# A change to a kernel

A Trainium2 kernel in raw Bass. Each change is traced through the code before it is run; then its result is given, and at the end why.

## The inputs

From the reference program:

~~~python
D_MODEL = 1024
BATCH = 1
SEQ = 256
DEPTH = 1
GRID_W = 64
D_MIX = D_MODEL
D_CONV = D_MIX // 2
D_ATTN = D_MIX - D_CONV
HEAD_DIM = 64
N_HEADS = D_ATTN // HEAD_DIM
CONV_WIDTH = 31
NA_ROWS = 8
NA_COLS = 16
D_FF = -(-8 * D_MODEL // (3 * 256)) * 256
D_IN = 2 * D_CONV + 3 * D_ATTN
EPS = 1e-6
DEPTH_2 = 2
CHUNK = 64
ATTN_WIDTH = D_MODEL // 2
ATTN_HEADS = ATTN_WIDTH // HEAD_DIM
ROPE_DIM = HEAD_DIM // 4
ROPE_THETA = 500000.0
IDX_HEADS = 4
IDX_DIM = 64
IDX_SCALE = (IDX_DIM ** -0.5) * (IDX_HEADS ** -0.5)
TOPK_MAX = 256
QBLOCK = 64
CONV_WIDTH_2 = D_MODEL // 2
CONV_GROUPS = 8
CONV_K = 3
N_BRANCH = 2
MLP_HIDDEN = 4 * D_MODEL
PROJ_SIZES = (ATTN_WIDTH, ATTN_WIDTH, ATTN_WIDTH, IDX_HEADS * IDX_DIM, IDX_DIM, IDX_HEADS,
              CONV_WIDTH_2, CONV_WIDTH_2, CONV_WIDTH_2, N_BRANCH * D_MODEL)
IN_COLS = sum(PROJ_SIZES)
_drawn_inputs = setup_inputs
def setup_inputs(seed=0):
    out = dict(first_inputs(seed))
    for name, value in second_inputs(seed + 1).items():
        if name != "x":
            out[name + "_2"] = value
    return out
def setup_inputs(seed=0):
    import zlib
    import numpy as np
    out = dict(_drawn_inputs(seed))
    spreads = {}
    factors = {'q_norm_g': 5.871,
     'k_norm_g': 7.095,
     'conv_ln_g': 2.86,
     'conv_ln_b': 3.057,
     'norm_final_2': 23.686,
     'rpb': 7.03,
     'norm2_g': 4.217,
     'norm_mix_2': 3.178,
     'norm_mlp_2': 9.408}
    for name, (base, spread) in spreads.items():
        noise = np.random.default_rng([zlib.crc32(name.encode()), seed]).standard_normal(out[name].shape)
        drawn = base * np.exp(spread * noise) if base else spread * noise
        out[name] = __import__('jax').numpy.asarray(drawn.astype(out[name].dtype))
    for name, factor in factors.items():
        out[name] = (out[name] * factor).astype(out[name].dtype)
    return out
~~~

## The kernel

This version passes the check below. Parts that the changes do not touch are left out, as marked.

~~~python
from contextlib import ExitStack, contextmanager
import numpy as np
import concourse.bass as bass
from concourse import mybir
F32 = mybir.dt.float32
F32R = mybir.dt.float32r
ALU = mybir.AluOpType
ACT = mybir.ActivationFunctionType
AX_X = mybir.AxisListType.X
P = 128
D = 1024
T = 256
NT = T // P
KD = D // P
HEADS, DH = 8, 64
DA = HEADS * DH
KA = DA // P
GRID_W, NA_ROWS, NA_COLS = 64, 8, 16
GRID_ROWS = T // GRID_W
TAPS = 31
# ... lines 21 to 38 left out
COLS = 256
UNIT = 2048
# ... lines 41 to 54 left out
G_N1, G_N2, G_DWB, G_LNG, G_LNB, G_QG, G_KG, G_LAYER = 0, 8, 16, 20, 24, 28, 29, 30
LG_MIX, LG_MLP, LG_CONV, LG_N = 0, 8, 16, 28
G_N = G_LAYER + LAYERS * LG_N
# ... lines 58 to 63 left out
SHIFTS = 4
SHIFT_CH = P // SHIFTS
TAP_SETS = (TAPS + SHIFTS - 1) // SHIFTS
SHIFTED = SHIFTS * (TAP_SETS - 1) + T
GROUPS = KA * SHIFTS
HALF_GROUPS = GROUPS // 2
DVE_SETS = 4
# ... lines 71 to 74 left out
class Unit:
# ... lines 76 to 79 left out
    def upto(self, back=0):
        return self.st - back + 1 + RING * self.turns
class Chain:
    def __init__(self, eng, sem):
        self.eng, self.sem, self.n, self.run = eng, sem, 0, 0
# ... lines 85 to 99 left out
def build(nc, d):
# ... lines 101 to 115 left out
    with ExitStack() as ctx:
        def sb(name, shape, dt=F32):
            return ctx.enter_context(nc.sbuf_tensor(name, shape, dt))
        def sem(name):
            return ctx.enter_context(nc.semaphore(name))
# ... lines 121 to 125 left out
        uhl = sb("uhl", [P, KD, 2 * T], F32R)
# ... lines 127 to 131 left out
        vtok = sb("vtok", [P, NT, DA])
        qT = sb("qT", [P, KA, T])
        kT = sb("kT", [P, KA, T])
# ... lines 135 to 139 left out
        ident = sb("ident", [P, P])
        ones = sb("ones", [P, P])
        grow = sb("grow", [P, P])
        krow = sb("krow", [TAP_SETS * GROUPS, P])
        gcol = sb("gcol", [P, G_N])
        kx = sb("kx", [P, TAP_SETS * GROUPS])
# ... lines 146 to 156 left out
        rnb = sb("rnb", [P, T])
# ... lines 158 to 166 left out
        uhi, ulo = uhl[:, :, 0:T], uhl[:, :, T:2 * T]
# ... lines 168 to 184 left out
        crow = qtok[0:DVE_SETS * SHIFTS * KA, 0, 0:P]
        rq = itmp[:, 2, 0:16]
        kcol = itmp[:, 1, 0:DVE_SETS * SHIFTS * KA]
        kst = [v.rearrange("p a b -> p (a b)").rearrange("p (g r m) -> p g r m", g=TAP_SETS, r=2)
# ... lines 189 to 191 left out
        acc = [ctx.enter_context(nc.psum_tensor(f"acc{i}", [P, 512], F32)) for i in range(4)]
        wide = [ctx.enter_context(nc.psum_tensor(f"wide{i}", [P, 2, 512], F32)) for i in range(2)]
        col = [wide[i // 2][:, i % 2, :] for i in range(4)]
        S_BANK, T_BANK, O_BANK = (acc[0], acc[1]), acc[2], acc[3]
        MU, VAR, CONV_BANK = col[1], col[2], (acc[2], acc[3], col[2], col[0])
        landed = [sem(f"landed{i}") for i in range(RING)]
        w_hi = sem("w_hi")
# ... lines 199 to 204 stand in the diff
        par_in = sem("par_in")
        rope_in = sem("rope_in")
        skew_in = sem("skew_in")
        shift_out = sem("shift_out")
        bias_in = sem("bias_in")
        gfin_in = sem("gfin_in")
        out_done = sem("out_done")
# ... lines 212 to 216 left out
        x_new = sem("x_new")
        sq_done = sem("sq_done")
        sd_done = sem("sd_done")
        u_ps = sem("u_ps")
        u_hi = sem("u_hi")
        u_lo = sem("u_lo")
        evac = sem("evac")
        fevac = sem("fevac")
# ... lines 225 to 229 left out
        glu = sem("glu")
# ... lines 231 to 247 left out
        kx_ps = sem("kx_ps")
        kx_sb = sem("kx_sb")
        conv_dve = sem("conv_dve")
        kst_ok = sem("kst_ok")
        sig = sem("sig")
        shift_in = sem("shift_in")
# ... lines 254 to 292 left out
        def whi_v(u, n=COLS):
            return whi[:, u.buf, :].rearrange("p (k n) -> p k n", n=n)
        def wlo_v(u, n=COLS):
            return wlo[:, u.buf, :].rearrange("p (k n) -> p k n", n=n)
# ... lines 297 to 300 left out
        def a_unit(j, turns=0):
            return Unit(j, turns)
        def l_unit(l, j, turns=0):
            return Unit(A_UNITS + j, L_UNITS // RING * l + turns)
        def rotate(eng, link, v, nh, tmp):
            x1, x2 = v[:, :, :, 0:ROPE_HALF], v[:, :, :, ROPE_HALF:2 * ROPE_HALF]
            cos = rope[:, :, 0:ROPE_HALF].unsqueeze(2).broadcast_to([P, NT, nh, ROPE_HALF])
            sin = rope[:, :, ROPE_HALF:2 * ROPE_HALF].unsqueeze(2).broadcast_to([P, NT, nh, ROPE_HALF])
            x1c, x2s, x2c, x1s = (tmp[:, r, 0:NT * nh * ROPE_HALF].rearrange("p (t h r) -> p t h r", t=NT, h=nh)
                                  for r in range(4))
            eng.tensor_tensor(x1c, x1, cos, ALU.mult)
            eng.tensor_tensor(x2s, x2, sin, ALU.mult)
            eng.tensor_tensor(x2c, x2, cos, ALU.mult)
            link(eng.tensor_tensor(x1s, x1, sin, ALU.mult))
            eng.tensor_tensor(x1, x1c, x2s, ALU.subtract)
            return eng.tensor_tensor(x2, x2c, x1s, ALU.add)
        def quarter_count(k, i):
            return 4 * k + i - 3
        def turned(k, i, c):
            return 8 * k + 2 * i + c // 2 + 1
        def quarter_bank(i, c, layer):
# ... lines 322 to 327 stand in the diff
            return chunk_count(k, 1 + 2 * (f // 4), f % 4)
        def bias(t, h):
            first = bias_run[:, h, (GRID_ROWS - 2 - 2 * t) * RPB_COLS:(GRID_ROWS - 2 - 2 * t) * RPB_COLS + 1]
            return bass.AP(tensor=first.tensor, offset=first.offset, ap=[first.ap[0], [RPB_COLS, GRID_ROWS], [1, GRID_W]])
        def mid(buf, s):
            return buf[:, 2 * s:2 * s + 2, :]
        def first_block(a):
            return isinstance(a, int) and a == 0
# ... lines 336 to 338 left out
        def t_bank(a, h):
            return (acc[2], col[3])[h % 2] if first_block(a) else T_BANK
# ... lines 341 to 344 left out
        def _(sp):
            def load(u, src, size=UNIT, free=...):
                free = u if free is ... else free
                if free is not None and not (isinstance(u.turns, int) and u.st < RING):
                    sp.wait_ge(w_lo, free.upto(RING))
                dst = raw[:, u.slot, 0:size].rearrange("p (k n) -> p k n", n=src.shape[-1])
                sp.dma_start(dst, src).then_inc(landed[u.slot], 16)
            for h in range(2):
                cs = slice(h * 512, h * 512 + 512)
                sp.dma_start(x[:, :, cs], d["x"][0].rearrange("(t p) n -> p t n", p=P)[:, :, cs]).then_inc(x_in[h], 16)
            first = w_in[:, :, A_COLS[0]:A_COLS[0] + COLS]
            into = raw[:, 0, :].rearrange("p (k n) -> p k n", n=COLS)
            sp.dma_start(into[:, 0:KD // 2, :], first[:, 0:KD // 2, :]).then_inc(half_in, 16)
            sp.dma_start(into[:, KD // 2:KD, :], first[:, KD // 2:KD, :]).then_inc(landed[0], 16)
            def shift_store(half):
                sp.wait_ge(glu, half + 1)
# ... lines 361 to 363 left out
            def shift(half):
# ... lines 365 to 367 left out
                for s in range(SHIFTS):
                    for c in range(2):
                        src = bass.AP(tensor=d["skew"].tensor, offset=scratch[half].offset + c * half_cu + s,
                                      ap=[[rows_cu, SHIFT_CH], [SHIFT_CH * rows_cu, SHIFTS], [1, SHIFTED]])
                        sp.dma_start(shifted[SHIFT_CH * s:SHIFT_CH * s + SHIFT_CH, SHIFTS * c:SHIFTS * c + SHIFTS, :], src)\
                            .then_inc(shift_in, 16)
# ... lines 374 to 376 left out
            for j in range(1, A_OUT):
# ... lines 378 to 382 left out
                if j == 1:
                    for s in range(SHIFTS):
                        n = (TAPS - s + SHIFTS - 1) // SHIFTS
                        sp.dma_start(krow[0:GROUPS * n, SHIFT_CH * s:SHIFT_CH * s + SHIFT_CH], taps_of(s, n)).then_inc(taps_in, 16)
                    sp.dma_start(crow, d["params"][G_N:G_N + DVE_SETS * SHIFTS * KA, :]).then_inc(taps_in, 16)
# ... lines 388 to 440 left out
            sp.wait_ge(w_lo, A_UNITS + LAYERS * L_UNITS - 2)
            sp.dma_start(gfin, d["norm_final_2"].partition_broadcast(P)).then_inc(gfin_in, 16)
            for t in range(NT):
                for h, ready in ((1, fin), (0, fin_act)):
                    sp.wait_ge(ready, t + 1)
                    cs = slice(h * 512, h * 512 + 512)
                    sp.dma_start(d["out"][0, t * P:(t + 1) * P, cs], xnt[:, t, cs]).then_inc(out_done, 16)
            sp.wait_ge(out_done, 2 * 16 * NT)
        @block.tensor
        def _(pe):
            def mm3(out, l_hi, l_lo, r_hi, r_lo, start, stop):
                pe.matmul(out, l_hi, r_hi, start=start, stop=False)
                pe.matmul(out, l_hi, r_lo, start=False, stop=False)
                return pe.matmul(out, l_lo, r_hi, start=False, stop=stop)
            def token_half(u, h, banks, n=DA, k=None, between=None):
                wh, wl = (w[:, u.buf, 0:KD // 2 * n].rearrange("p (k n) -> p k n", n=n) for w in (whi, wlo))
                pe.wait_ge(w_hi, u.upto())
                for t in range(NT):
                    for f in range(4):
                        tok = slice(t * P, t * P + P)
                        if k is not None:
                            pe.wait_ge(u_lo, chunk_count(k, 2 * h + t, f))
# ... lines 463 to 466 left out
                pe.wait_ge(w_lo, u.upto())
                for t in range(NT):
                    for f in range(4):
                        mm = pe.matmul(banks[t][:, 0:n], uhi[:, 4 * h + f, t * P:t * P + P], wl[:, f, :],
                                       start=False, stop=h == 1 and f == 3)
                mm.then_inc(used, 1)
            def col_features(u, bank, hi_in, lo_in, kc=KD, between=None):
                for c in range(COLS // P):
                    for k in range(kc):
                        cs = slice(c * P, c * P + P)
                        mm = mm3(bank[:, c * T:c * T + T], whi_v(u)[:, k, cs], wlo_v(u)[:, k, cs],
                                 hi_in[:, k, :], lo_in[:, k, :], k == 0, k == kc - 1)
                    if c == 0 and between:
                        between()
                mm.then_inc(used, 1)
            def wide_high(u, n, c, f):
                pe.matmul(col[2 * n + c][:], whi_v(u)[:, f, c * P:c * P + P], uhl[:, f, :], start=f == 0, stop=False)
            def wide_low(u, n):
                pe.wait_ge(w_lo, u.upto())
                for c in range(COLS // P):
                    for f in range(KD):
                        mm = pe.matmul(col[2 * n + c][:, 0:T], wlo_v(u)[:, f, c * P:c * P + P], uhl[:, f, 0:T],
                                       start=False, stop=f == KD - 1)
                mm.then_inc(used, 1)
            def wide_features(u, n, between=None):
                pe.wait_ge(w_hi, u.upto())
                for c in range(COLS // P):
                    for f in range(KD):
                        wide_high(u, n, c, f)
                    if c == 0 and between:
                        between()
                wide_low(u, n)
            def wide_features_after(k, u, n):
                pe.wait_ge(w_hi, u.upto())
                for h in range(2):
                    for c in range(COLS // P):
                        for f in range(4 * h, 4 * h + 4):
                            if c == 0:
                                pe.wait_ge(u_lo, feature_count(k, f))
                            wide_high(u, n, c, f)
# ... lines 507 to 525 stand in the diff
                    if h == 1 and between:
                        between()
                    for c in range(2):
                        tok = slice(t * P, t * P + P)
                        cs = slice(h * 512, h * 512 + 512)
                        mm = mm3(acc[2 * t + h][:], hi_in[:, c, tok], lo_in[:, c, tok],
                                 whi_v(u, D)[:, c, cs], wlo_v(u, D)[:, c, cs], start and c == 0, stop and c == 1)
                return mm
            def rows(u, hi_in, lo_in, start, stop):
                rows_half(u, 0, hi_in, lo_in, start, stop)
# ... lines 536 to 545 stand in the diff
                        pe.wait_ge(u_lo, chunk_count(k, i - 2, 3))
                    tr = pe.transpose(quarter_bank(i, c, layer), x[:, t, f * P:f * P + P], ident[:])
                    if c % 2:
                        tr.then_inc(u_ps, 1)
            def last_rows(parts, k=None, ready=None, layer=False):
                for i, (t, h) in enumerate(QUARTERS):
                    tok, cs = slice(t * P, t * P + P), slice(h * 512, h * 512 + 512)
                    for n, (u, hi_in, lo_in) in enumerate(parts):
                        if i == 0 and ready:
                            ready(n)
                        for c in range(2):
                            mm = mm3(acc[2 * t + h][:], hi_in[:, c, tok], lo_in[:, c, tok],
                                     whi_v(u, D)[:, c, cs], wlo_v(u, D)[:, c, cs], False, n == len(parts) - 1 and c == 1)
                        if i == 3:
                            mm.then_inc(used, 1)
                    if i < 3:
                        mm.then_inc(acc_ok, 1)
                    if k is not None and i in (1, 2):
                        turn_quarter(k, i - 1, layer)
                if k is not None:
                    turn_quarter(k, 2, layer)
            def spread_rn(bank, count):
                pe.wait_ge(diag_ok, count)
                for t in range(NT):
                    mm = pe.matmul(bank[:, t * P:t * P + P], ones[:], diag[:, t, :], start=True, stop=True)
                mm.then_inc(rb_ps, 1)
            def keep_warm(n, bank=col[0]):
                for _ in range(n):
                    pe.matmul(bank[:], zeros[:, 0:P], zeros[:], start=True, stop=True)
            def parameter_transposes():
                pe.wait_ge(par_in, 16)
# ... lines 577 to 585 stand in the diff
                    for c in range(2):
                        for t in range(NT):
                            f = 2 * b + c
                            tr = pe.transpose(bank[:, c * T + t * P:c * T + t * P + P], tok[:, t, f * P:f * P + P], ident[:])
                    tr.then_inc(qk_ps, 1)
            def score_pair(a, p):
                pe.wait_ge(qk_T, 4 * a + 4)
                if p >= 1:
                    pe.wait_ge(s_max, HEADS * a + 2 * p)
                for t in range(NT):
                    n = keys(a, t)
                    for e in range(2):
                        off = DH * e
                        mm = pe.matmul(S_BANK[e][:, t * T:t * T + n], qT[off:off + DH, p, t * P:t * P + P],
                                       kT[off:off + DH, p, 0:n], start=True, stop=not first_block(a))
                        if t == NT - 1 and not first_block(a):
                            mm.then_inc(s_ps, 1)
                    for e in range(2 if first_block(a) else 0):
                        mm = pe.matmul(S_BANK[e][:, t * T:t * T + n], ident16[:], wmask[:].rearrange("p r c -> p (r c)"),
                                       start=False, stop=True)
                        if t == NT - 1:
                            mm.then_inc(s_ps, 1)
            def turn_probs(a, h):
# ... lines 609 to 614 left out
                for kt in range(NT):
                    for t in range(NT):
                        if kt * P >= keys(a, t):
                            continue
                        tr = pe.transpose(t_bank(a, h)[:, kt * T + t * P:kt * T + t * P + P],
                                          expo[h % 4][:, t, kt * P:kt * P + P], ident[:])
                tr.then_inc(p_ps, 1)
            def value_pair(a, p):
# ... lines 623 to 625 left out
                for kt in range(NT):
                    t0 = 0 if kt * P < keys(a, 0) else P
                    for e in range(2):
                        off, h = DH * e, 2 * p + e
                        mm = pe.matmul(O_BANK[off:off + DH, t0:T], vtok[:, kt, h * DH:h * DH + DH],
                                       prob[:, e, kt * T + t0:kt * T + T], start=kt == 0, stop=kt == NT - 1)
                        if kt == NT - 1:
                            mm.then_inc(o_ps, 1)
# ... lines 634 to 646 stand in the diff
            def convolve(c):
                first = DVE_SETS if c < 2 else 0
                for g in range(first, TAP_SETS):
                    for q in range(SHIFTS):
                        mm = pe.matmul(CONV_BANK[c][SHIFT_CH * q:SHIFT_CH * q + SHIFT_CH, 0:T], kst[2 * (c % 2) + q // 2][:, g, q % 2, :],
                                       shifted[:, SHIFTS * (c % 2) + q, SHIFTS * g:SHIFTS * g + T], start=g == first, stop=g == TAP_SETS - 1)
# ... lines 653 to 662 stand in the diff
                    pe.wait_ge(kx_sb, 2)
# ... lines 664 to 690 stand in the diff
            for p in range(HEADS // 2):
                if p + 1 < HEADS // 2:
                    score_pair(0, p + 1)
                pe.wait_ge(evac, A_TOKENS - 1 if p == 0 else A_TOKENS)
                if p == 0:
                    pe.wait_ge(kst_ok, 2)
                    pe.wait_ge(shift_in, 2 * 16 * 2 * SHIFTS)
                else:
                    value_pair(0, p - 1)
                if p < 2:
                    convolve(2 + p)
                    turn_probs(0, 2 * p)
                elif p == 2:
                    pe.wait_ge(conv_sb, KA)
                    for c in range(KA):
                        mm = pe.matmul(MU[:, 0:T], ones[:], y[:, c, :], start=c == 0, stop=c == KA - 1)
                    mm.then_inc(ln_mu, 1)
                    turn_probs(0, 2 * p)
                turn_probs(0, 2 * p + 1)
                if p == 2:
                    pe.wait_ge(w_lo, a_unit(A_OUT).upto())
# ... lines 712 to 715 left out
            for c in range(KA):
                mm = pe.matmul(VAR[:, 0:T], ones[:], lnsq[:, c, :], start=c == 0, stop=c == KA - 1)
            mm.then_inc(ln_var, 1)
            value_pair(0, HEADS // 2 - 1)
            first_rows(1, lambda: pe.wait_ge(o_lo, HEADS // 2)).then_inc(used, 1)
            u, r = a_unit(A_OUT + 1), A_OUT_ROWS[1]
            pe.wait_ge(w_lo, u.upto())
            rows(u, mhi[:, 2 * r:2 * r + 2, :], mlo[:, 2 * r:2 * r + 2, :], False, False)
            def conv_rows(i):
                pe.wait_ge(w_lo, a_unit(A_OUT + 2 + i).upto())
# ... lines 726 to 731 left out
            def ff_block(q, turns, start):
# ... lines 733 to 739 left out
                pe.wait_ge(w_lo, down.upto())
# ... lines 741 to 747 left out
            pe.wait_ge(w_lo, a_unit(A_UNITS - 1).upto())
            pe.wait_ge(ff_lo, FF_BLOCKS)
            last_rows([(a_unit(A_UNITS - 1), mid(mhi, 0), mid(mlo, 0))], 2, layer=True)
            for l in range(LAYERS):
                k = 2 + 2 * l
                for j in range(L_CONV):
# ... lines 754 to 756 left out
                    if j >= 10:
                        pe.wait_ge(fevac, A_FEATURES + L_FEAT * l + j - 9)
# ... lines 759 to 767 left out
                    if j == 3:
# ... lines 769 to 773 left out
                        for t in range(NT):
                            tr = pe.transpose(acc[1][:, t * P:t * P + P], iktok[:, t, :], ident[:])
                        tr.then_inc(idx_ps, 1)
                    if j == 4:
                        pe.wait_ge(idx_T, 2 * l + 2)
                        pe.wait_ge(rb_sb, 3 + l)
                        for h in range(IDX_HEADS):
                            off = 64 * (h % 2)
                            for t in range(NT):
                                mm = pe.matmul(acc[h][:, t * T:t * T + T], iqT[off:off + 64, h // 2, t * P:t * P + P],
# ... lines 784 to 839 left out
                pe.wait_ge(w_lo, l_unit(l, L_UNITS - 1).upto())
# ... lines 841 to 844 left out
        def _(act):
            chain = Chain(act, act_chain)
            def split(u, size=UNIT):
                act.wait_ge(landed[u.slot], u.landed)
                if not (isinstance(u.turns, int) and u.st < SPLIT):
                    act.wait_ge(used, u.upto(SPLIT))
                act.activation(whi[:, u.buf, 0:size], raw[:, u.slot, 0:size], ACT.Copy).then_inc(w_hi, 1)
            def raw_hi(k, gain, at, middle=None, layer=False):
                for i, (t, h) in enumerate(QUARTERS):
                    if i == 2 and middle:
                        middle()
                    for c in range(4):
                        f = 4 * h + c
                        if c % 2 == 0:
                            act.wait_ge(u_ps, turned(k, i, c))
                        act.activation(uhi[:, f, t * P:t * P + P], quarter_bank(i, c, layer), ACT.Copy,
                                       scale=gain[:, at + f:at + f + 1]).then_inc(u_hi, 1)
            def squares(k):
                if isinstance(k, int) and k == 0:
                    for h in range(2):
                        act.wait_ge(x_in[h], 16)
                else:
                    act.wait_ge(x_new, quarter_count(k, 3))
# ... lines 868 to 870 left out
            def deviations(k):
                act.wait_ge(sq_done, NT * k + NT)
                act.activation(sd[:, 0:NT], ss[:, 0:NT], ACT.Sqrt, bias=eps[:, 0:1], scale=1.0 / D).then_inc(sd_done, 1)
            def spread_rn(bank, count):
                act.wait_ge(rb_ps, count)
                act.activation(rnb[:], bank[:, 0:T], ACT.Copy).then_inc(rb_sb, 1)
# ... lines 877 to 881 left out
            def copy_probs(a, h):
# ... lines 883 to 885 left out
                if first_block(a):
                    act.activation(prob[:, h % 2, :], t_bank(a, h)[:], ACT.Copy).then_inc(p_T, 1)
                else:
                    act.activation(prob[:, h % 2, 0:T], T_BANK[:, 0:T], ACT.Copy)
                    act.activation(prob[:, h % 2, T + P:2 * T], T_BANK[:, T + P:2 * T], ACT.Copy).then_inc(p_T, 1)
            def o_split(a, p):
                act.wait_ge(o_ps, HEADS * a + 2 * p + 2)
                act.activation(mhi[:, KA + p, :], O_BANK[:, 0:T], ACT.Copy).then_inc(o_hi, 1)
            def evacuate_tokens(u, n, dst):
                act.wait_ge(used, u.upto())
                for t in range(NT):
                    out = act.activation(dst[:, t, :], col[2 * (n % 2) + t][:], ACT.Copy, scale=rn[:, t:t + 1])
                out.then_inc(evac, 1)
            def copy_turned(a, n, dst, gain=1.0):
                for b in range(2):
                    act.wait_ge(qk_ps, 4 * a + 2 * n + b + 1)
                    act.activation(dst[:, 2 * b:2 * b + 2, :], acc[2 * n + b][:].rearrange("p (c t) -> p c t", c=2),
                                   ACT.Copy, scale=gain).then_inc(qk_T, 1)
            act.dma_start(grow[0:G_N, :], d["params"][0:G_N, :]).then_inc(par_in, 16)
            def parameters():
                act.wait_ge(par_ps, 1)
                act.activation(gcol[:], col[0][:, 0:G_N], ACT.Copy).then_inc(par_sb, 1)
                act.activation(qg[:], col[0][:, G_QG:G_QG + 1], ACT.Copy, scale=SCALE).then_inc(par_sb, 1)
                act.wait_ge(par_sb, 2)
            def split_half(h):
# ... lines 911 to 922 stand in the diff
            for j in range(A_OUT):
                u = a_unit(j)
                n = (j - 6) // 2
                if j == 6 or j == 8:
# ... lines 927 to 948 stand in the diff
                    if j == 5:
                        act.wait_ge(diag_ok, 1)
                    if j == 9:
                        act.wait_ge(glu, 2)
                    evacuate_tokens(u, j // 2, (qtok, ktok, vtok)[j // 2 - 2])
            exps(0, 1)
            split(a_unit(A_OUT + 2))
# ... lines 956 to 978 left out
            for c in range(KA):
                act.wait_ge(ln_y, c + 1)
                act.activation(lne[:, c, :], y[:, c, :], ACT.Sigmoid, bias=gcol[:, G_LNB + c:G_LNB + c + 1],
                               scale=gcol[:, G_LNG + c:G_LNG + c + 1]).then_inc(ln_e, 1)
            split(a_unit(A_OUT + 3))
            for p in range(2):
                act.wait_ge(c_ok, p + 1)
                act.activation(mhi[:, 2 * p:2 * p + 2, :], y[:, 2 * p:2 * p + 2, :], ACT.Copy).then_inc(c_hi, 1)
# ... lines 987 to 993 left out
            def gate_low(q, gate):
                act.wait_ge(used, gate.upto())
                act.activation(ff_e[q].rearrange("p (c t) -> p c t", c=2), wide[0][:, :, T:2 * T], ACT.Copy).then_inc(ff_b, 1)
# ... lines 997 to 999 left out
            def up_low(q, up):
                act.wait_ge(used, up.upto())
                act.activation(ff_e[1 - q].rearrange("p (c t) -> p c t", c=2), wide[1][:, :, T:2 * T], ACT.Copy).then_inc(ff_c, 1)
            def ff_split(h, s, count):
                act.wait_ge(ff_ok, count)
                act.activation(mid(mhi, s), h.rearrange("p (c t) -> p c t", c=2), ACT.Copy).then_inc(ff_hi, 1)
# ... lines 1006 to 1132 left out
        def _(dve):
# ... lines 1134 to 1139 left out
            def residual(k, i, unit, scaled):
# ... lines 1141 to 1146 left out
                if scaled:
                    add = dve.scalar_tensor_tensor(xq, acc[2 * t + h][:], rn[:, t:t + 1], xq, ALU.mult, ALU.add)
                else:
                    add = dve.tensor_tensor(xq, acc[2 * t + h][:], xq, ALU.add)
                add.then_inc(x_new, 1)
            def raw_norm(k, gain, at, unit, scaled, middle=None, layer=False):
                def lo(i):
                    t, h = QUARTERS[i]
                    tok = slice(t * P, t * P + P)
                    for c in range(4):
                        f = 4 * h + c
                        if c % 2 == 0:
                            dve.wait_ge(u_hi, chunk_count(k, i, c + 1))
                        dve.scalar_tensor_tensor(ulo[:, f, tok], quarter_bank(i, c, layer),
                                                 gain[:, at + f:at + f + 1], uhi[:, f, tok].bitcast(F32),
                                                 ALU.mult, ALU.subtract).then_inc(u_lo, 1)
                if unit:
                    residual(k, 0, unit, scaled)
                    residual(k, 1, unit, scaled)
                lo(0)
                if unit:
                    residual(k, 2, unit, scaled)
                lo(1)
                if unit:
                    residual(k, 3, unit, scaled)
                if middle:
                    middle()
                lo(2)
                lo(3)
# ... lines 1176 to 1181 left out
            def softmax_max(a, h):
# ... lines 1183 to 1186 left out
                for t in range(NT):
                    n = keys(a, t)
                    add = bias(t, h) if first_block(a) else wk[:, t, 0:n]
# ... lines 1190 to 1193 left out
                dve.tensor_scalar(nmx[:, h % 4, :], mx[:, h % 4, :], -1.0, None, ALU.mult).then_inc(s_max, 1)
# ... lines 1195 to 1208 left out
            def split_half(h):
                cs = slice(h * UNIT // 2, h * UNIT // 2 + UNIT // 2)
                dve.wait_ge((half_hi, w_hi)[h], 1)
                dve.tensor_tensor(wlo[:, 0, cs], raw[:, 0, cs], whi[:, 0, cs].bitcast(F32), ALU.subtract)\
                    .then_inc((half_lo, w_lo)[h], 1)
            def conv_taps():
                n = 0
                for w in range(DVE_SETS * SHIFTS):
                    for c in range(2):
                        if w:
                            dve.wait_ge(conv_dve, n - 1)
                        tap = kcol[:, w * KA + c:w * KA + c + 1]
                        if w == 0:
                            ins = dve.tensor_scalar(y[:, c, :], cu[:, c, 0:T], tap,
                                                    gcol[:, G_DWB + c:G_DWB + c + 1], ALU.mult, ALU.add)
                        else:
                            ins = dve.scalar_tensor_tensor(y[:, c, :], cu[:, c, w:w + T], tap, y[:, c, :],
                                                           ALU.mult, ALU.add)
                        ins.then_inc(conv_dve, 1)
# ... lines 1228 to 1241 stand in the diff
                dve.wait_ge(glu, i + 1)
            def tap_stationaries(half):
                if half == 0:
                    dve.wait_ge(kx_sb, 1)
                    dve.wait_ge(consts, 4)
                    for s in range(SHIFTS):
                        at = slice(SHIFT_CH * s, SHIFT_CH * s + SHIFT_CH)
                        ins = dve.tensor_copy(mask32[at, :], ident[at, at])
                    link(ins)
                kxv = kx[:].rearrange("p (g r) -> p g r", r=GROUPS)
                for n, out in enumerate(kst):
                    r = HALF_GROUPS * half + 2 * n
                    g = 0 if half else DVE_SETS
                    shape = [P, TAP_SETS - g, 2, SHIFT_CH]
                    ins = dve.tensor_tensor(out[:, g:TAP_SETS, :, :], kxv[:, g:TAP_SETS, r:r + 2].unsqueeze(3).broadcast_to(shape),
                                            mask32.unsqueeze(1).unsqueeze(1).broadcast_to(shape), ALU.mult)
# ... lines 1258 to 1260 left out
                ins.then_inc(kst_ok, 1)
            def conv_evac(c):
                dve.wait_ge(conv_ps, c + 1)
                if c < 2:
                    dve.wait_ge(conv_dve, DVE_TAPS)
                    dve.tensor_tensor(y[:, c, :], CONV_BANK[c][:, 0:T], y[:, c, :], ALU.add).then_inc(conv_sb, 1)
                    return
                dve.tensor_scalar(y[:, c, :], CONV_BANK[c][:, 0:T], gcol[:, G_DWB + c:G_DWB + c + 1], None, ALU.add)\
                    .then_inc(conv_sb, 1)
            def norm_probs(h):
                dve.wait_ge(s_exp, NT * (h + 1))
                link(dve.reciprocal(rden[:, h % 4, :], den[:, h % 4, :]))
                for t in range(NT):
                    ins = dve.tensor_scalar(expo[h % 4][:, t, :], expo[h % 4][:, t, :], rden[:, h % 4, t:t + 1], None, ALU.mult)
                ins.then_inc(p_ok, 1)
            dve.memset(zeros[:], 0.0).then_inc(consts, 1)
            dve.memset(eps[:], EPS).then_inc(consts, 1)
# ... lines 1278 to 1291 stand in the diff
                    scale_gate_a(j // 2)
                if j in (2, 4):
                    gated(j // 2 - 1)
                if j in (6, 8):
                    n = (j - 6) // 2
                    tok = (qtok, ktok)[n][:].rearrange("p t (h d) -> p (t h) d", d=DH)
                    dve.wait_ge(qsq, n + 1)
                    dve.tensor_reduce(ss[:], xn[:, 0:2, :].rearrange("p t (h d) -> p (t h) d", d=DH), AX_X, ALU.add)\
                        .then_inc(qss, 1)
                    dve.wait_ge(qsd, n + 1)
                    link(dve.reciprocal(rq, sd[:]))
                    dve.tensor_tensor(tok, tok, rq.unsqueeze(2).broadcast_to([P, NT * HEADS, DH]), ALU.mult)\
                        .then_inc(qk_tok, 1)
                    split(a_unit(j + 2))
                if j == 1:
                    tap_stationaries(0)
                if j == 2:
# ... lines 1309 to 1318 stand in the diff
            softmax_max(0, 1)
            for p in range(HEADS // 2):
                for e in range(2):
                    h = 2 * p + e
                    norm_probs(h)
                    if h + 2 < HEADS:
                        softmax_max(0, h + 2)
# ... lines 1326 to 1331 left out
                for c in range(2 if p == 2 else 0):
                    f = slice(2 * c, 2 * c + 2)
# ... lines 1334 to 1341 left out
            for c in range(KA):
                dve.tensor_tensor(y[:, c, :], y[:, c, :], lnr, ALU.mult).then_inc(ln_y, 1)
# ... lines 1344 to 1348 left out
            for p in range(2):
                f = slice(2 * p, 2 * p + 2)
                dve.wait_ge(ln_e, 2 * p + 2)
                dve.tensor_tensor(y[:, f, :], lnz[:, f, :], lne[:, f, :], ALU.mult).then_inc(c_ok, 1)
            for p in range(2):
                f = slice(2 * p, 2 * p + 2)
                dve.wait_ge(c_hi, p + 1)
                dve.tensor_tensor(mlo[:, f, :], y[:, f, :], mhi[:, f, :].bitcast(F32), ALU.subtract).then_inc(c_lo, 1)
# ... lines 1357 to 1362 left out
            def gate_sum(q, count):
                e = ff_e[q].rearrange("p (c t) -> p c t", c=2)
                dve.wait_ge(ff_b, count)
                dve.tensor_tensor(e, wide[0][:, :, 0:T], e, ALU.add).then_inc(ff_a, 1)
            def gate_scale(q, count):
                e = ff_e[q].rearrange("p (c t) -> p c t", c=2)
                dve.wait_ge(ff_a, count)
                dve.tensor_tensor(e, e, rnb[:].unsqueeze(1).broadcast_to([P, 2, T]), ALU.mult).then_inc(ff_g, 1)
            def up_sum(q, count):
                v = ff_e[1 - q].rearrange("p (c t) -> p c t", c=2)
                dve.wait_ge(ff_c, count)
                dve.tensor_tensor(v, wide[1][:, :, 0:T], v, ALU.add).then_inc(ff_d, 1)
# ... lines 1375 to 1378 left out
            def gated_up(q):
                dve.tensor_tensor(ff_h[q], ff_h[q], ff_e[1 - q], ALU.mult).then_inc(ff_ok, 1)
            def ff_split(h, s, count):
                dve.wait_ge(ff_hi, count)
                dve.tensor_tensor(mid(mlo, s), h.rearrange("p (c t) -> p c t", c=2), mid(mhi, s).bitcast(F32),
                                  ALU.subtract).then_inc(ff_lo, 1)
# ... lines 1385 to 1615 left out
~~~

## The check

Each version is built for the chip and then run in the instruction-level simulator with its race detector on. The run must end, and the outputs must be finite and agree with the reference within bounds. A version can fail by a data race, a semaphore race, a deadlock, NaN or inf, wrong values, a read of memory that it has not written, or a refusal by the build. The simulator fills memory that was never written with NaN and refuses most reads of bytes that still belong to an earlier tile.

## Change 1, to the kernel above

~~~diff
--- before.py
+++ after.py
@@ -199,6 +199,8 @@
         w_lo = sem("w_lo")
         used = sem("used")
         x_in = [sem(f"x_in{h}") for h in range(2)]
+        a_low = sem("a_low")
+        a_sum = sem("a_sum")
         half_in = sem("half_in")
         half_hi = sem("half_hi")
         half_lo = sem("half_lo")
@@ -322,6 +324,8 @@
             pair = ((acc[0], col[2]), (acc[2], col[3]), (acc[1], col[0] if layer else acc[0]),
                     (acc[3], col[1] if layer else acc[2]))[i]
             return pair[c // 2][:, c % 2 * P:c % 2 * P + P]
+        def first_bank(f):
+            return acc[f // 2][:, f % 2 * T:f % 2 * T + T]
         def chunk_count(k, i, c):
             return 16 * k + 4 * i + c + 1
         def feature_count(k, f):
@@ -507,19 +511,19 @@
                         if h == 0 and c == 0:
                             turn_quarter(k, 3)
                 wide_low(u, n)
-            def col_features_after(k, u, bank, ready=None):
+            def first_features(u):
                 for h in range(2):
-                    if ready:
-                        ready(h)
+                    pe.wait_ge((half_hi, w_hi)[h], 1)
                     for c in range(COLS // P):
                         for f in range(4 * h, 4 * h + 4):
                             if c == 0:
-                                pe.wait_ge(u_lo, feature_count(k, f))
-                            cs = slice(c * P, c * P + P)
-                            mm = mm3(bank[:, c * T:c * T + T], whi_v(u)[:, f, cs], wlo_v(u)[:, f, cs],
-                                     uhi[:, f, :], ulo[:, f, :], f == 0 and c == 0, f == KD - 1 and c == 1)
-                        if h == 0 and c == 0 and not ready:
-                            turn_quarter(k, 3)
+                                pe.wait_ge(u_lo, 2 * f + 2)
+                            wide_high(u, 0, c, f)
+                    pe.wait_ge((half_lo, w_lo)[h], 1)
+                    for c in range(COLS // P):
+                        for f in range(4 * h, 4 * h + 4):
+                            mm = pe.matmul(col[c][:, 0:T], wlo_v(u)[:, f, c * P:c * P + P], uhl[:, f, 0:T],
+                                           start=False, stop=f == KD - 1)
                 mm.then_inc(used, 1)
             def rows_half(u, t, hi_in, lo_in, start, stop, between=None):
                 for h in range(2):
@@ -536,10 +540,7 @@
                 rows_half(u, 1, hi_in, lo_in, start, stop).then_inc(used, 1)
             def turn_quarter(k, i, layer=False):
                 t, h = QUARTERS[i]
-                if isinstance(k, int) and k == 0:
-                    pe.wait_ge(x_in[h], 16)
-                else:
-                    pe.wait_ge(x_new, quarter_count(k, i))
+                pe.wait_ge(x_new, quarter_count(k, i))
                 for c in range(4):
                     f = 4 * h + c
                     if i >= 2 and c == 2 and not layer:
@@ -577,9 +578,9 @@
                 pe.transpose(col[0][:, 0:G_N], grow[0:G_N, :], ident[0:G_N, 0:G_N]).then_inc(par_ps, 1)
             def tap_transposes():
                 pe.wait_ge(taps_in, 16 * (SHIFTS + 2))
-                pe.transpose(col[2][:, 0:TAP_SETS * GROUPS], krow[:], ident[:])
+                pe.transpose(acc[2][:, 0:TAP_SETS * GROUPS], krow[:], ident[:])
                 n = DVE_SETS * SHIFTS * KA
-                pe.transpose(col[2][:, P:P + n], crow, ident[0:n, 0:n]).then_inc(kx_ps, 1)
+                pe.transpose(acc[2][:, P:P + n], crow, ident[0:n, 0:n]).then_inc(kx_ps, 1)
             def turn(tok, n):
                 for b in range(2):
                     bank = acc[2 * n + b]
@@ -634,13 +635,12 @@
             pe.wait_ge(consts, 4)
             keep_warm(WARM_START)
             parameter_transposes()
-            for i in range(4):
-                turn_quarter(0, i)
-            def first_half(h):
-                if h:
-                    pe.wait_ge(w_lo, 1)
-                else:
-                    pe.wait_ge(half_lo, 1)
+            for f in range(KD):
+                if f % 4 == 0:
+                    pe.wait_ge(x_in[f // 4], 16)
+                for t in range(NT):
+                    tr = pe.transpose(first_bank(f)[:, t * P:t * P + P], x[:, t, f * P:f * P + P], ident[:])
+                tr.then_inc(u_ps, 1)
             def first_scores():
                 pe.wait_ge(wmask_ok, 5)
                 score_pair(0, 0)
@@ -653,10 +653,10 @@
                 mm.then_inc(conv_ps, 1)
             for j in range(A_OUT):
                 u = a_unit(j)
-                if 0 < j < 4:
-                    pe.wait_ge(w_lo, u.upto())
-                if j in (4, 6):
-                    pe.wait_ge(fevac, j - 2)
+                if 2 <= j <= 4:
+                    pe.wait_ge(a_sum, j - 1)
+                if j == 6:
+                    pe.wait_ge(a_sum, 4)
                 if j == 8:
                     pe.wait_ge(evac, 1)
                 if j == 2:
@@ -664,27 +664,27 @@
                 if j == 3:
                     pe.wait_ge(rb_sb, 1)
                 if j == 0:
-                    col_features_after(0, u, col[0], first_half)
+                    first_features(u)
                 elif j < 4:
-                    col_features(u, col[j % 4], uhi, ulo)
+                    wide_features(u, j % 2)
                 else:
                     n = j // 2 % 2
                     token_half(u, j % 2, col[2 * n:2 * n + 2], between=first_scores if j == A_OUT - 1 else None)
                 if j == 0:
                     tap_transposes()
                 if j == 1:
-                    spread_rn(col[3], 1)
-                if j == 6:
-                    pe.wait_ge(kst_ok, 1)
-                    pe.wait_ge(shift_in, 16 * 2 * SHIFTS)
-                    convolve(0)
-                    convolve(1)
+                    spread_rn(acc[3], 1)
                 if j == 7 or j == 8:
                     n = j - 7
                     pe.wait_ge(qk_tok, n + 1)
                     if n:
                         pe.wait_ge(conv_sb, 2)
                     turn((qtok, ktok)[n], n)
+                if j == 7:
+                    pe.wait_ge(kst_ok, 1)
+                    pe.wait_ge(shift_in, 16 * 2 * SHIFTS)
+                    convolve(0)
+                    convolve(1)
             def first_rows(t, between):
                 r = A_OUT_ROWS[0]
                 return rows_half(a_unit(A_OUT), t, mhi[:, 2 * r:2 * r + 2, :], mlo[:, 2 * r:2 * r + 2, :], True, False, between)
@@ -911,12 +911,22 @@
                 cs = slice(h * UNIT // 2, h * UNIT // 2 + UNIT // 2)
                 act.wait_ge((half_in, landed[0])[h], 16)
                 act.activation(whi[:, 0, cs], raw[:, 0, cs], ACT.Copy).then_inc((half_hi, w_hi)[h], 1)
+            def low_part(j):
+                act.wait_ge(used, a_unit(j).upto())
+                if j >= 2:
+                    act.wait_ge(glu, 1)
+                act.activation(vtok[:, j % 2, :].rearrange("p (c t) -> p c t", c=2), wide[j % 2][:, :, T:2 * T], ACT.Copy)\
+                    .then_inc(a_low, 1)
             act.wait_ge(consts, 4)
             act.activation(sd[:, 2:3], eps[:, 0:1], ACT.Sqrt)
             parameters()
-            raw_hi(0, gcol, G_N1, lambda: split_half(0))
-            split_half(1)
+            for f in range(KD):
+                act.wait_ge(u_ps, f + 1)
+                act.activation(uhi[:, f, :], first_bank(f), ACT.Copy, scale=gcol[:, G_N1 + f:G_N1 + f + 1]).then_inc(u_hi, 2)
+                if f % 4 == 3:
+                    split_half(f // 4)
             split(a_unit(1))
+            low_part(0)
             split(a_unit(2))
             squares(0)
             deviations(0)
@@ -927,22 +937,25 @@
                     act.wait_ge(evac, j // 2 - 2)
                     act.activation(xn[:, 0:2, :], (qtok, ktok)[n][:], ACT.Square).then_inc(qsq, 1)
                 if j:
+                    if j == 9:
+                        copy_turned(0, 1, kT, gcol[:, G_KG:G_KG + 1])
                     split(a_unit(j + 2))
+                if 0 < j < 4:
+                    low_part(j)
                 if j == 6 or j == 8:
                     act.wait_ge(qss, n + 1)
                     act.activation(sd[:], ss[:], ACT.Sqrt, bias=eps[:, 0:1], scale=1.0 / DH).then_inc(qsd, 1)
                 if j == 9:
-                    copy_turned(0, 1, kT, gcol[:, G_KG:G_KG + 1])
                     exps(0, 0)
                 if j == 8:
                     copy_turned(0, 0, qT, qg[:])
                 if j == 0:
                     act.wait_ge(kx_ps, 1)
-                    act.activation(kx[:], col[2][:, 0:TAP_SETS * GROUPS], ACT.Copy).then_inc(kx_sb, 1)
-                    act.activation(kcol, col[2][:, P:P + DVE_SETS * SHIFTS * KA], ACT.Copy).then_inc(kx_sb, 1)
+                    act.activation(kx[:], acc[2][:, 0:TAP_SETS * GROUPS], ACT.Copy).then_inc(kx_sb, 1)
+                    act.activation(kcol, acc[2][:, P:P + DVE_SETS * SHIFTS * KA], ACT.Copy).then_inc(kx_sb, 1)
                 elif j in (1, 3):
                     if j == 1:
-                        spread_rn(col[3], 1)
+                        spread_rn(acc[3], 1)
                     act.wait_ge(fevac, j)
                     act.activation(vtok[:, 0, :], vtok[:, 0, :], ACT.Sigmoid).then_inc(sig, 1)
                 elif j in (5, 7, 9):
@@ -1228,14 +1241,18 @@
                         n += 1
                         yield c
             taps = conv_taps()
+            def halves_sum(j):
+                v = vtok[:, j % 2, :].rearrange("p (c t) -> p c t", c=2)
+                dve.wait_ge(a_low, j + 1)
+                dve.tensor_tensor(v, wide[j % 2][:, :, 0:T], v, ALU.add).then_inc(a_sum, 1)
             def scale_gate_a(i):
-                dve.wait_ge(used, a_unit(2 * i).upto())
-                dve.tensor_tensor(vtok[:, 0, :].rearrange("p (c t) -> p c t", c=2), col[2 * i][:].rearrange("p (c t) -> p c t", c=2),
-                                  rnb[:].unsqueeze(1).broadcast_to([P, 2, T]), ALU.mult).then_inc(fevac, 1)
+                v = vtok[:, 0, :].rearrange("p (c t) -> p c t", c=2)
+                dve.wait_ge(a_sum, 2 * i + 1)
+                dve.tensor_tensor(v, v, rnb[:].unsqueeze(1).broadcast_to([P, 2, T]), ALU.mult).then_inc(fevac, 1)
             def gated(i):
-                dve.wait_ge(used, a_unit(2 * i + 1).upto())
+                dve.wait_ge(a_sum, 2 * i + 2)
                 dve.wait_ge(sig, i + 1)
-                dve.tensor_tensor(vtok[:, 1, :], col[2 * i + 1][:], vtok[:, 0, :], ALU.mult).then_inc(fevac, 1)
+                dve.tensor_tensor(vtok[:, 1, :], vtok[:, 1, :], vtok[:, 0, :], ALU.mult).then_inc(fevac, 1)
                 dve.wait_ge(fevac, 2 * i + 2)
                 dve.tensor_tensor(cu[:, 2 * i:2 * i + 2, PAD:PAD + T], vtok[:, 1, :].rearrange("p (c t) -> p c t", c=2),
                                   rnb[:].unsqueeze(1).broadcast_to([P, 2, T]), ALU.mult).then_inc(glu, 1)
@@ -1278,14 +1295,21 @@
             dve.memset(ones[:], 1.0 / DA).then_inc(consts, 1)
             link(dve.memset(cu[:], 0.0))
             dve.wait_ge(par_sb, 2)
-            raw_norm(0, gcol, G_N1, None, False, lambda: split_half(0))
-            split_half(1)
+            for f in range(KD):
+                dve.wait_ge(u_hi, 2 * f + 2)
+                dve.scalar_tensor_tensor(ulo[:, f, :], first_bank(f), gcol[:, G_N1 + f:G_N1 + f + 1], uhi[:, f, :].bitcast(F32),
+                                         ALU.mult, ALU.subtract).then_inc(u_lo, 2)
+                if f % 4 == 3:
+                    split_half(f // 4)
             split(a_unit(1))
+            halves_sum(0)
             split(a_unit(2))
             inverse(1)
             for j in range(A_OUT):
                 if j and j not in (6, 8):
                     split(a_unit(j + 2))
+                if 0 < j < 4:
+                    halves_sum(j)
                 if j == 1:
                     dve.wait_ge(rb_sb, 1)
                 if j in (1, 3):
@@ -1309,10 +1333,9 @@
                     dve.wait_ge(kx_sb, 2)
                 for _ in range(TAPS_AT[j]):
                     next(taps)
-                if j == 7:
+                if j == 8:
                     conv_evac(0)
                     conv_evac(1)
-                if j == 8:
                     tap_stationaries(1)
             dve.wait_ge(bias_in, 16 * 2)
             softmax_max(0, 0)
~~~

### Trace

1. The hunks, in order.
   - New semaphores `a_low`, `a_sum`.
   - `first_bank(f)` names `acc[f // 2]`, half `f % 2`.
   - `first_features` replaces `col_features_after` and writes `col[0]`, `col[1]`.
   - `turn_quarter` loses its k=0 branch and that branch's `x_in` wait.
   - `tap_transposes` moves from `col[2]` to `acc[2]`.
   - The opening PE loop transposes eight features, one `u_ps` each.
   - The PE j-loop swaps its `w_lo` and `fevac` waits for `a_sum`, uses `wide_features` for j=1..3, sends `spread_rn` to `acc[3]`, and moves `convolve(0)` and `convolve(1)` from j=6 to j=7, after `turn`.
   - ACT gains `low_part(j)` (waits `used` and `glu`, increments `a_low`), a per-feature loop, and `copy_turned` for K before the split at j=9.
   - DVE gains `halves_sum(j)` (waits `a_low`, increments `a_sum`); `scale_gate_a` and `gated` now read `vtok`; `conv_evac` moves from j=7 to j=8.

2. Counts of the opening loop. `u_ps` ends at 8, as before (4 quarters of 2). `u_hi` and `u_lo` go up by 2 per feature and end at 16, which is `chunk_count(0, 3, 3)` = 16. `first_features` waits `u_lo >= 2*f + 2`: 2 for f=0, 8 for f=3, 16 for f=7. These agree with DVE's increments.

3. Banks of the opening loop. Feature 0 goes to `acc[0][:, 0:256]` and increments `u_ps` to 1. PE then transposes feature 1 into `acc[0][:, 256:512]`. ACT needs only `act.wait_ge(u_ps, f + 1)`, so it may read the first half while PE writes the second half of one bank. DVE, after `u_hi >= 2`, may read half 0 while ACT reads half 1. No printed wait separates them. The Trainium skill's PSUM page says that two engines in one bank and quadrant collide even on disjoint columns. The old code incremented `u_ps` only on odd c, after both chunks of a bank. This is a possible bank conflict; whether two accesses meet depends on timing, and whether the checker works by bank or by address is not printed.

4. Does `first_features` overwrite `col[0]` before the parameters are read? DVE runs `dve.wait_ge(par_sb, 2)` before its first `u_lo`, and both ACT reads of `col[0]` increment `par_sb`. The `u_lo` wait closes it.

5. The two weight halves. `(half_hi, w_hi)[h]` and `(half_lo, w_lo)[h]` reach 1 from the two `split_half` calls, which precede `split(a_unit(1))` on ACT and DVE. Thus value 1 does mean unit 0 in both cases. In `first_features`, f=0 has `start=True` with N=512 per bank, and the low product accumulates on columns 0:256 of that bank. `col[0]` and `col[1]` are separate banks, so the flag of one leaves the other alone.

6. `acc[2]` for the taps. All DVE reads of features 4 and 5 are done, because `first_features` waited for `u_lo` 16. `spread_rn(acc[3], 1)` follows the same order. PE still has the j=2 wait `pe.wait_ge(kx_sb, 2)`, and the convolutions in `acc[2]` come later.

7. Reuse of the wide banks by PE. At j=2 PE waits `a_sum >= 1`, which frees wide[0]; at j=3 it waits 2 for wide[1]; at j=4 it waits 3 for wide[0]; at j=6 it waits 4 for wide[1]. The j=1 trip uses wide[1], which nothing has used in this phase. The removed `w_lo` wait is inside `wide_low`, and `w_hi` inside `wide_features`.

8. First trips across engines. PE finishes unit 0, so `used` = 1. ACT `low_part(0)` waits 1 and gives `a_low` = 1. DVE `halves_sum(0)` waits 1 and gives `a_sum` = 1. At j=1 PE gives `used` = 2, ACT `low_part(1)` gives `a_low` = 2, and DVE `halves_sum(1)` gives `a_sum` = 2. ACT then copies the rn row for `rb_sb` = 1. DVE waits that and runs `scale_gate_a(0)`, giving `fevac` = 1; ACT's sigmoid gives `sig` = 1. This trip flows.

9. Trip j=2. Does `low_part(2)` get its `glu`? ACT, after `split(a_unit(4))`, runs `low_part(2)`: it waits `used >= 3`, then `if j >= 2: act.wait_ge(glu, 1)`, and only then the activation that makes `a_low` 3. `glu` is incremented by the last `tensor_tensor` of `gated(i)` on DVE.

10. Where does DVE issue `gated(0)`? In the loop the order is `split(a_unit(j + 2))`, then `if 0 < j < 4: halves_sum(j)`, then the `j == 1` wait, then `if j in (1, 3)`, then `if j in (2, 4): gated(j // 2 - 1)`. So at j=2 `halves_sum(2)` is issued before `gated(0)`. `halves_sum(2)` starts with `dve.wait_ge(a_low, j + 1)`, which is `a_low >= 3`.

11. Can the wait be met otherwise? `low_part` is the only printed increment of `a_low`, and it has run for j=0 and j=1 only, so the value is 2. ACT is in program order and holds `low_part(2)` at `glu >= 1`. `glu` is 0: no `gated` ran at j=0 or j=1, since its test is `j in (2, 4)`. Every printed `glu` increment is in `gated`. SP's `shift_store` only waits on `glu`. The loop closes: ACT waits for DVE's `gated(0)`, which stands behind DVE's `halves_sum(2)`, which waits for ACT's `low_part(2)`.

12. The reason for the `glu` wait is the buffer: `low_part(2)` overwrites `vtok[:, 0, :]`, which `gated(0)` reads. The wait is needed for the data, but the order on DVE makes it unreachable. No timing alters this, as both engines' streams are fixed.

13. Remaining places. PE completes j=2, since its `a_sum >= 1` is met, then stops at j=3 on `a_sum` or at j=4 on `a_sum >= 3`. The reordered convolution, `copy_turned` and `conv_evac` are never reached.

14. Weighing. The cycle at j=2 holds on every schedule. The bank overlap of step 3 comes earlier in time but depends on overlap and on how the checker treats disjoint columns of one bank. The forecast is that ACT and DVE will wait on each other for ever at j=2, with a bank conflict as the second possibility.

Verdict before the run: it deadlocks (chance of passing: 3 in 100).

### Result

The version failed with a data race.

~~~text
PsumBankConflict: PSUM bank conflict (core 0): Activation READ(acc0) and the earlier PE WRITE(acc0) both use PSUM bank 0, partitions 0-31, and nothing orders them: the earlier instruction is PE instruction #11 and engine Activation is only synchronized with PE instructions through #9.
Prior Instruction I-558 :  PE Matmult out=[dt.float32@acc0_set+384:[[512, 128], [1, 128]]] in=[dt.float32@ident_set:[[128, 128], [1, 128]], dt.float32@x_set+1152:[[2048, 128], [1, 128]]] start_tensor_calc=True stop_tensor_calc=True is_transpose=True tile_size=(128, 128) tile_position=(0, 0)  update:S[u_ps]++1
Current Instruction I-5501 : ACT Activation out=[dt.float32r@uhl_set:[[4096, 128], [1, 256]]] in=[dt.float32@acc0_set:[[512, 128], [1, 256]], 0, dt.float32@gcol_set:[[86, 128], [1, 1]], 0] func=ActivationFunctionType.Copy  update:S[u_hi]+=2
~~~

## Trying a fix

Step 3 found it: ACT instruction I-5501 reads feature 0 in acc0, while PE write I-558, at column 384, belongs to feature 1. `first_bank` and its one-feature `u_ps` counts cause this. Repair: separate neighbours, order bank reuse by `u_lo`. Steps 9-11's cycle also needs `gated(0)` before `halves_sum(2)`.

~~~diff
--- before.py
+++ after.py
@@ -326,5 +326,5 @@
             return pair[c // 2][:, c % 2 * P:c % 2 * P + P]
         def first_bank(f):
-            return acc[f // 2][:, f % 2 * T:f % 2 * T + T]
+            return acc[f % 4][:, f // 4 * T:f // 4 * T + T]
         def chunk_count(k, i, c):
             return 16 * k + 4 * i + c + 1
@@ -639,4 +639,6 @@
                 if f % 4 == 0:
                     pe.wait_ge(x_in[f // 4], 16)
+                if f >= 4:
+                    pe.wait_ge(u_lo, 2 * f - 6)
                 for t in range(NT):
                     tr = pe.transpose(first_bank(f)[:, t * P:t * P + P], x[:, t, f * P:f * P + P], ident[:])
@@ -1309,6 +1311,4 @@
                 if j and j not in (6, 8):
                     split(a_unit(j + 2))
-                if 0 < j < 4:
-                    halves_sum(j)
                 if j == 1:
                     dve.wait_ge(rb_sb, 1)
@@ -1317,4 +1317,6 @@
                 if j in (2, 4):
                     gated(j // 2 - 1)
+                if 0 < j < 4:
+                    halves_sum(j)
                 if j in (6, 8):
                     n = (j - 6) // 2
~~~

Features f and f + 4 now share a bank, and `u_lo >= 2 * f - 6` puts both reads of feature f - 4 before the new transpose. `gated(0)` raises `glu` before `halves_sum(2)` waits for `a_low`, so `low_part(2)` proceeds; the `a_sum` counts are unchanged. The main risk is the convolution moved to j=7: left-out SP waits before later loads may depend on `conv_ps` or `conv_sb`. A pass is more likely than not. Chance of passing: 72 in 100.

The patched version passed the check.

The run confirms that the conflict is gone and that no deadlock follows; the patched version was not run on a chip. The patch cures the bank fault by giving neighbouring features different banks and by ordering the reuse of each bank. The move of `halves_sum` behind `gated` passed only together with it, so no run proves that hunk alone. From feature 4 on PE waits for DVE's read of feature f - 4, and `halves_sum(1)` now waits behind `rb_sb`. The forecast's fear of left-out SP waits was a guess, and nothing blocked.

## Why change 1 failed

The rule that decides, in the message and in the Trainium skill's PSUM page, goes by bank and quadrant, so disjoint columns do not excuse a missing wait. Before the change `u_ps` rose only after two chunks, and `quarter_bank` went on to another bank for the next two.

On a chip, the same page measures TensorE writes against ScalarE reads, disjoint columns included, as raising `PSUM_COLLISION`, with the colliding reads mostly getting wrong data, where the accesses overlap.

The trace in hindsight. Step 3 found the failing pair and then discounted it: "whether two accesses meet depends on timing, and whether the checker works by bank or by address is not printed". The check runs with the race detector on, and the message faults the pair because "nothing orders them", so a missing wait is enough. Step 14 then ranked the later deadlock first, although the pair is unordered on every schedule and lies in the opening loop, before the j-loop.

The deadlock of steps 9 to 12 follows from the printed order, but it was not run, since the conflict ended the run. The patched version does not have it, as it puts `gated(0)` ahead of `halves_sum(2)`.

Step 13 is loose: `a_sum` reaches 2, so j=3's wait is met and PE stops at j=4, which needs 3.

To carry over. When two engines use one PSUM bank in the same quadrant, check that waits order each pair of their accesses, one way or the other, with disjoint columns and two reads included. Rank such an unordered pair ahead of a deadlock that lies later in the program.
